# A change to a kernel

A Trainium2 kernel in raw Bass. Each change is traced through the code before it is run; then its result is given, and at the end why.

## The inputs

From the reference program:

~~~python
D_MODEL = 1024
BATCH = 1
SEQ = 256
DEPTH = 2
CONV_WIDTH = D_MODEL // 2
CONV_K = 3
N_HEADS = 8
QK_NOPE_DIM = 64
QK_ROPE_DIM = 32
V_HEAD_DIM = 64
QK_HEAD_DIM = QK_NOPE_DIM + QK_ROPE_DIM
Q_LORA_RANK = 256
KV_LORA_RANK = 128
ROPE_THETA = 10000.0
Q_BLOCK = 128
N_BRANCHES = 2
IN_COLS = 3 * CONV_WIDTH + Q_LORA_RANK + KV_LORA_RANK + QK_ROPE_DIM + N_BRANCHES * D_MODEL
N_EXPERTS = 16
N_GROUPS = 4
EXPERTS_PER_GROUP = N_EXPERTS // N_GROUPS
TOP_K = 2
D_EXPERT = 256
D_SHARED = 256
EPS = 1e-6
kernel_name = "hybrid_conv_mla_grouped_moe_adaln_encoder"
_drawn_inputs = setup_inputs
def setup_inputs(seed: int = 0) -> dict:
    key = jax.random.key(seed)
    ks = jax.random.split(key, 32)
    f32 = jnp.float32
    def nrm(k, shape, fan_in, mult=1.0):
        return jax.random.normal(k, shape, f32) * (mult * fan_in ** -0.5)
    def gain(k, shape):
        return 1.0 + 0.02 * jax.random.normal(k, shape, f32)
    x = jax.random.normal(ks[0], (BATCH, SEQ, D_MODEL), f32)
    c = jax.random.normal(ks[1], (BATCH, D_MODEL), f32)
    offset = jax.random.randint(ks[2], (BATCH, 1), 0, SEQ, dtype=jnp.int32)
    positions = jnp.broadcast_to(jnp.arange(SEQ, dtype=jnp.int32)[None, :], (BATCH, SEQ)) + offset
    L = DEPTH
    return {
        'x': x,
        'c': c,
        'positions': positions,
        'w_ada': nrm(ks[3], (L, D_MODEL, 6 * D_MODEL), D_MODEL, 0.5),
        'b_ada': 0.01 * jax.random.normal(ks[4], (L, 6 * D_MODEL), f32),
        'g_mix': gain(ks[5], (L, D_MODEL)),
        'g_ffn': gain(ks[6], (L, D_MODEL)),
        'w_in': nrm(ks[7], (L, D_MODEL, IN_COLS), D_MODEL),
        'conv_w': nrm(ks[8], (L, CONV_K, CONV_WIDTH), CONV_K),
        'g_q_a': gain(ks[9], (L, Q_LORA_RANK)),
        'w_uq': nrm(ks[10], (L, Q_LORA_RANK, N_HEADS * QK_HEAD_DIM), Q_LORA_RANK),
        'g_kv_a': gain(ks[11], (L, KV_LORA_RANK)),
        'w_ukv': nrm(ks[12], (L, KV_LORA_RANK, N_HEADS * (QK_NOPE_DIM + V_HEAD_DIM)), KV_LORA_RANK),
        'g_qn': gain(ks[13], (L, QK_HEAD_DIM)),
        'g_kn': gain(ks[14], (L, QK_HEAD_DIM)),
        'w_conv_out': nrm(ks[15], (L, CONV_WIDTH, D_MODEL), CONV_WIDTH),
        'w_attn_out': nrm(ks[16], (L, N_HEADS * V_HEAD_DIM, D_MODEL), N_HEADS * V_HEAD_DIM),
        'w_o': nrm(ks[17], (L, D_MODEL, D_MODEL), D_MODEL),
        'w_router': nrm(ks[18], (D_MODEL, N_EXPERTS), D_MODEL),
        'b_router': 0.01 * jax.random.normal(ks[19], (N_EXPERTS,), f32),
        'w_e_gate': nrm(ks[20], (L, N_EXPERTS, D_MODEL, D_EXPERT), D_MODEL),
        'w_e_up': nrm(ks[21], (L, N_EXPERTS, D_MODEL, D_EXPERT), D_MODEL),
        'w_e_down': nrm(ks[22], (L, N_EXPERTS, D_EXPERT, D_MODEL), D_EXPERT),
        'w_s_gate': nrm(ks[23], (L, D_MODEL, D_SHARED), D_MODEL),
        'w_s_up': nrm(ks[24], (L, D_MODEL, D_SHARED), D_MODEL),
        'w_s_down': nrm(ks[25], (L, D_SHARED, D_MODEL), D_SHARED),
    }
def setup_inputs(seed=0):
    import zlib
    import numpy as np
    out = dict(_drawn_inputs(seed))
    spreads = {}
    factors = {'g_q_a': 8.0, 'g_kv_a': 5.121, 'g_qn': 8.0, 'g_kn': 8.0}
    for name, (base, spread) in spreads.items():
        noise = np.random.default_rng([zlib.crc32(name.encode()), seed]).standard_normal(out[name].shape)
        drawn = base * np.exp(spread * noise) if base else spread * noise
        out[name] = __import__('jax').numpy.asarray(drawn.astype(out[name].dtype))
    for name, factor in factors.items():
        out[name] = (out[name] * factor).astype(out[name].dtype)
    return out
~~~

## The kernel

This version passes the check below. Parts that the changes do not touch are left out, as marked.

~~~python
from contextlib import ExitStack
import numpy as np
import concourse.bass as bass
from concourse import mybir
from concourse.alu_op_type import AluOpType as ALU
ACT = mybir.ActivationFunctionType
AX = mybir.AxisListType
F32 = mybir.dt.float32
BF16 = mybir.dt.bfloat16
I32 = mybir.dt.int32
F32R = mybir.dt.float32r
P = 128
EPS = 1e-6
ROPE_THETA = 10000.0
BANK = 512
SLOTS = 64
HIGH_BITS = -4096
# ... lines 18 to 20 left out
    def __init__(self, sem, per_layer=1):
        self.sem, self.per_layer = sem, per_layer
    def __call__(self, layer, n=1):
        return self.sem, layer * self.per_layer + n
def trunk(nc, x, c, positions, w_ada, b_ada, g_mix, g_ffn, w_in, conv_w, g_q_a, w_uq, g_kv_a, w_ukv,
          g_qn, g_kn, w_conv_out, w_attn_out, w_o, w_router, b_router, w_e_gate, w_e_up, w_e_down,
          w_s_gate, w_s_up, w_s_down, out):
    _, S, D = x.shape
    L = w_in.shape[0]
    CW = w_conv_out.shape[1]
    QR, KR = w_uq.shape[1], w_ukv.shape[1]
    E, F = w_e_gate.shape[1], w_e_gate.shape[3]
    DH = g_qn.shape[1]
    NH = w_uq.shape[2] // DH
    VD = w_attn_out.shape[1] // NH
    ND = w_ukv.shape[2] // NH - VD
# ... lines 37 to 40 left out
    T = S // P
    C = D // P
    NB = CW // P
    LAT = QR + KR + RD
    QB = QR // P
    PAIRS = E // 2
# ... lines 47 to 49 left out
    ITERS = EXTRAS // 2
# ... lines 51 to 54 left out
    assert (S, D, CW, QR, KR, F, E, NH, DH, VD) == (256, 1024, 512, 256, 128, 256, 16, 8, 96, 64)
# ... lines 56 to 58 left out
    o_gb = o_ga + D
    with ExitStack() as ctx:
        def sb(name, shape, dt=F32):
            return ctx.enter_context(nc.sbuf_tensor(name, shape, dt))
        def signal(name, per_layer=1):
            return Signal(ctx.enter_context(nc.semaphore(name)), per_layer)
        ring = sb("ring", [P, RING, CHUNK])
        w_lat = sb("w_lat", [P, QB * NH * DH + NH * (ND + VD)])
        uq_sb = w_lat[:, 0:QB * NH * DH].rearrange("p (k n) -> p k n", k=QB)
        ukv_sb = w_lat[:, QB * NH * DH:]
        sdown_sb = sb("sdown_sb", [P, FC, D])
        router_sb = sb("router_sb", [P, C, E])
        x_sb = sb("x_sb", [P, T, D])
        gate_rows = sb("gate_rows", [P, 2, D])
        ada_row = sb("ada_row", [P, BANK])
        ada_bias = sb("ada_bias", [P, 2, BANK])
# ... lines 75 to 91 left out
        pos_i = sb("pos_i", [P, T], I32)
# ... lines 93 to 104 left out
        combine = sb("combine", [P, T, E])
        lengths = sb("lengths", [P, E])
# ... lines 107 to 112 stand in the diff
        hT = sb("hT", [P, C, S])
        hT_end = nc.sbuf_base
        work = sb("work", [P, 17928])
        work_end = nc.sbuf_base
        def over(name, start, shape):
            nc.sbuf_base = start
            t = nc.alloc_sbuf_tensor(name, shape, F32R)
            nc.sbuf_base = work_end
            return t
        def work_address(a):
            return work_end - 4 * (17928 - a)
        def part(a, *shape):
            n = int(np.prod(shape))
            names = "abcd"[:len(shape)]
            v = work[:, a:a + n]
            if len(shape) == 1:
                return v
            return v.rearrange(f"p ({' '.join(names)}) -> p {' '.join(names)}",
                               **{k: s for k, s in zip(names, shape)})
        xn = part(0, T, D)
        merged = part(0, C, S)
        cc_tmp = part(2048, 2, BANK)
        u = part(3072, NB, S + 2)
        yc = part(4104, NB, S)
        qk = part(5128, T, 2, NH, DH)
        sq = part(8200, 2 * NH, DH)
        lat_n = part(8200, T, QR + KR)
        ada_acc = part(3072, 4 * BANK)
        v_sb = part(9736, T, NH, VD)
        qkT = part(10760, 2, 2, S)
        tanh_b = part(11784, C, S)
        oT = part(13832, NH // 2, S)
        probs = part(14856, 2, T, S)
        rot_tmp = part(14856, 4, 2 * NH, HALF)
        probsT = part(15880, 2, T, S)
        latT = part(15880, QB + 1, S)
        tanh_a = part(16904, 2, BANK)
        unused = part(16904, T, QR + KR)
        angle = part(11784, 3, T, 2, HALF)
        rows = part(13832, P)
        c_rows = part(14200, P)[0:C, :]
# ... lines 154 to 162 stand in the diff
        s_tanh = part(16384, FC, S)
        s_act = part(16896, FC, S)
        aT = part(17408, FC, P)
        router_out = part(17664, S)
        x_masked = part(8192, T, D)
        x_low = over("x_low", work_address(0), [P, T, D])
        x_high = over("x_high", hT_end - 4 * C * S, [P, T, D])
        listing = part(4096, 2048)
# ... lines 171 to 180 left out
        onehot_x = over("onehot_x", work_address(4096 + 1024), [P, T, 2, SLOTS])
        weighted_x = listing[:, 1280:1536].rearrange("p (t e s) -> p t e s", t=T, e=2)
        psum = ctx.enter_context(nc.psum_tensor("psum", [P, 8, BANK], F32))
# ... lines 184 to 214 left out
        xnT_ready = signal("x_turned", 8)
# ... lines 216 to 222 left out
        up_psum = signal("up_projections_in_psum", 2 * T)
# ... lines 224 to 264 left out
        s_down_psum = signal("shared_down_issued")
        gather_psum = signal("gathered_in_psum", 2 * C)
# ... lines 267 to 274 stand in the diff
        aT_psum = signal("expert_act_turned", PAIRS)
        aT_ready = signal("aT_ready", PAIRS)
# ... lines 277 to 282 stand in the diff
        extras_ready = signal("extras_listed")
        x_loaded_w = signal("extra_weights_loaded")
# ... lines 285 to 287 left out
        x_turned = signal("extra_onehot_turned")
# ... lines 289 to 294 left out
        x_aT_psum = signal("extra_act_turned")
        x_aT = signal("extra_aT_ready")
# ... lines 297 to 302 stand in the diff
            number[key] = len(chunks)
            chunks.append((pieces, freed_by))
        def ada_chunks(s, parts=range(4)):
            w = w_ada[s // 3, :, (s % 3) * 4 * BANK:(s % 3 + 1) * 4 * BANK].rearrange("(c p) n -> p c n", p=P)
# ... lines 307 to 312 left out
        for l in range(L):
# ... lines 314 to 318 left out
            in_chunk(l, "ga0", o_ga, BANK, unit_psum(l, 12))
            ada_chunks(3 * l + 1, [0])
            in_chunk(l, "ga1", o_ga + BANK, BANK, unit_psum(l, 14))
            ada_chunks(3 * l + 1, [1, 2])
            in_chunk(l, "gb0", o_gb, BANK, unit_psum(l, 16))
            ada_chunks(3 * l + 1, [3])
            in_chunk(l, "gb1", o_gb + BANK, BANK, unit_psum(l, 18))
# ... lines 326 to 328 left out
            for i in range(2):
                chunk((f"wo{i}", l), [(C, 0, 0, w_o[l, :, i * BANK:(i + 1) * BANK].rearrange("(c p) n -> p c n", p=P))],
# ... lines 331 to 335 left out
            for i in range(PAIRS + 1):
                for part_no in range(2 if i < PAIRS else 0):
                    rows_of = slice(part_no * D // 2, (part_no + 1) * D // 2)
# ... lines 339 to 346 left out
            for k in range(3):
                chunk(("extra", l, k), [], moe_psum(l))
# ... lines 349 to 368 left out
        def _(sp):
            sp.wait_ge(c_loaded.sem, 16)
            def load_pair(l, j):
                slots = [ring[:, number["extra", l, k] % RING, :] for k in range(3)]
                for k in range(2):
                    e = sp.value_load(extra_expert[0:1, bass.ds(2 * j + k, 1)], min_val=0, max_val=E - 1)
                    dst = slots[k].rearrange("p (c n) -> p c n", c=C)
                    for at, w in ((0, w_e_gate), (F, w_e_up)):
                        sp.dma_start(dst[:, :, at:at + F], w[l, bass.ds(e, 1)].rearrange("e (c p) n -> p (e c) n", p=P)) \
                            .then_inc(x_loaded_w.sem, 16)
                    dst = slots[2].rearrange("p (k n) -> p k n", k=2 * FC)
                    sp.dma_start(dst[:, k * FC:(k + 1) * FC, :],
                                 w_e_down[l, bass.ds(e, 1)].rearrange("e (c p) n -> p (e c) n", p=P)) \
                        .then_inc(x_loaded_w.sem, 16)
            def load_first_extras(l):
                for k in range(3):
                    sp.wait_ge(*chunks[number["extra", l, k] - RING][1])
                sp.wait_ge(*extras_ready(l))
                listed = sp.value_load(n_extras[0:1, 0:1], min_val=0, max_val=EXTRAS)
                with sp.If(listed > 0):
                    load_pair(l, 0)
                return listed
            def load_further_extras(l, listed):
                before = sp.value_load(passes_before[0:1, 0:1], min_val=0, max_val=L * ITERS)
                with sp.Fori(1, ITERS) as j:
                    with sp.If(listed > 2 * j):
                        sp.wait_ge(x_free.sem, j + before + 1)
                        load_pair(l, j)
            for n, (pieces, _) in enumerate(chunks):
# ... lines 398 to 402 left out
                if n >= RING and pieces:
                    sp.wait_ge(*chunks[n - RING][1])
                for rows, a, at, src in pieces:
                    width = src.shape[2]
                    dst = ring[:, n % RING, :].rearrange("p (k n) -> p k n", k=rows)[:, a:a + src.shape[1], at:at + width]
                    sp.dma_start(dst, src).then_inc(slot_loaded[n % RING].sem, 16)
                if n == 0:
                    sp.dma_start(x_sb[:, :, :], x[0].rearrange("(t p) d -> p t d", p=P)).then_inc(x_loaded.sem, 16)
                if n == 1:
                    sp.wait_ge(params_loaded.sem, 16 * (9 + T))
# ... lines 413 to 419 stand in the diff
                        if l:
                            sp.wait_ge(*s_down_psum(l - 1))
                        sp.dma_start(sdown_sb[:, :, :], w_s_down[l].rearrange("(c p) n -> p c n", p=P)) \
                            .then_inc(sdown_loaded.sem, 16)
            load_further_extras(L - 1, listed)
            sp.wait_ge(*moe_added(L - 1))
            sp.dma_start(out[0].rearrange("(t p) d -> p t d", p=P), x_sb[:, :, :]).then_inc(out_stored.sem, 16)
            sp.wait_ge(out_stored.sem, 16)
        @block.gpsimd
        def _(gp):
# ... lines 430 to 438 left out
            gp.affine_select(out=tri[:, :], in_=tri[:, :], compare_op=ALU.is_gt, fill=0.0, base=0,
# ... lines 440 to 451 left out
            def gates(l, which):
# ... lines 453 to 456 left out
                for j in range(2):
                    q = 32 * (first + j)
                    ins = gp.partition_broadcast(gate_rows[:, which, j * BANK:(j + 1) * BANK], ada_row[q:q + 1, :], P)
# ... lines 460 to 472 left out
        def _(act):
            def load_bias(s):
                if s >= 2:
                    act.wait_ge(*ada_row_ready(0, s - 1))
                for j in range(4):
                    a = ((s % 3) * 4 + j) * BANK
                    act.dma_start(ada_bias[32 * j:32 * j + 32, s % 2, :],
                                  b_ada[s // 3, a:a + BANK].partition_broadcast(32)) \
# ... lines 481 to 483 left out
            nc.scalar.activation(c_tmp[:, 0, :], psum[:, 5, 0:C], ACT.Tanh, scale=0.5) \
# ... lines 485 to 501 left out
            def mod_columns(s, bank):
                act.wait_ge(*ada_turned(0, s + 1))
                src = psum[:, bank, :].rearrange("p (b j r) -> p j b r", b=4, r=32)[:, :, :, 0]
                nc.scalar.activation(mod_cols[:, (s // 3) % 2, s % 3, :].rearrange("p (j b) -> p j b", b=4), src,
                                     ACT.Identity).then_inc(mod_ready.sem, 1)
# ... lines 507 to 518 left out
            def modulate_half(l, which):
                act.wait_ge(*gain_ready(l, which + 1))
                for b in range(2):
                    act.wait_ge(*xnT_ready(l, 4 * which + b + 1))
                    for k in range(2):
                        q = 2 * b + k
                        ins = nc.scalar.activation(hT[:, q, :], psum[:, 3 + b, k * S:(k + 1) * S], ACT.Identity,
                                                   bias=sh_of(l, which)[:, q:q + 1],
                                                   scale=gain[:, l % 2, which, q:q + 1])
# ... lines 528 to 533 left out
            for l in range(L):
# ... lines 535 to 537 left out
                for t in range(T):
                    act.wait_ge(*lat_psum(l, t + 1))
                    nc.scalar.activation(unused[:, t, 0:QR], psum[:, 2 + t, 0:QR], ACT.Square,
                                         accum_out=sumsq[:, t, 0:1])
                    nc.scalar.activation(unused[:, t, QR:], psum[:, 2 + t, QR:QR + KR], ACT.Square,
                                         accum_out=sumsq[:, t, 1:2]).then_inc(lat_squares.sem, 1)
                def copy_cc(j):
                    act.wait_ge(*unit_psum(l, 2 * j + 1))
                    nc.scalar.activation(cc_tmp[:, j, :], psum[:, 0, :], ACT.Identity).then_inc(cc_ready.sem, 1)
# ... lines 547 to 555 left out
                for n, (t, what, bank) in enumerate(((0, "q", 2), (0, "kv", 4), (1, "q", 6), (1, "kv", 2))):
                    act.wait_ge(*up_psum(l, n + 1))
# ... lines 558 to 562 left out
                    else:
                        src = psum[:, bank:bank + 2, :].rearrange("p b (h d) -> p (b h) d", d=ND + VD)
                        nc.scalar.activation(qk[:, t, 1, :, 0:ND], src[:, :, 0:ND], ACT.Identity)
                        nc.scalar.activation(v_sb[:, t, :, :], src[:, :, ND:], ACT.Identity) \
# ... lines 567 to 574 left out
                def copy_ya(j):
                    act.wait_ge(*unit_psum(l, 7 + j))
                    nc.scalar.activation(merged[:, 2 * j:2 * j + 2, :].rearrange("p c s -> p (c s)"),
                                         psum[:, j % 2, :], ACT.Identity, scale=0.5).then_inc(ya_ready.sem, 1)
                def tanh_unit(n):
                    act.wait_ge(*unit_psum(l, n + 1))
                    if n < 14:
# ... lines 582 to 584 left out
                        nc.scalar.activation(tanh_a[:, j % 2, :], psum[:, n % 2, :], ACT.Tanh, scale=0.5) \
                            .then_inc(ga_tanh.sem, 1)
                    else:
                        j = n - 14
                        nc.scalar.activation(tanh_b[:, 2 * j:2 * j + 2, :].rearrange("p c s -> p (c s)"),
                                             psum[:, n % 2, :], ACT.Tanh, scale=0.5).then_inc(gb_tanh.sem, 1)
# ... lines 591 to 597 left out
                def copy_qkT(h):
# ... lines 599 to 601 left out
                    nc.scalar.activation(qkT[0:DH, h % 2].rearrange("p a s -> p (a s)"), psum[0:DH, 2, :],
                                         ACT.Identity).then_inc(qkT_ready.sem, 1)
                copy_qkT(0)
                for h in range(NH):
# ... lines 606 to 610 left out
                    for t in range(T):
                        ins = nc.scalar.activation(probs[:, h % 2, t, :], psum[:, 4 + h % 2, t * S:(t + 1) * S], ACT.Exp,
                                                   bias=bias_m[:, h % 2, t:t + 1], scale=SCALE,
                                                   accum_out=denom[:, h % 2, t:t + 1])
# ... lines 615 to 622 left out
                    nc.scalar.activation(probsT[:, h % 2].rearrange("p a s -> p (a s)"), psum[:, 6, :],
                                         ACT.Identity).then_inc(pT_ready.sem, 1)
# ... lines 625 to 630 left out
                nc.scalar.activation(router_out[0:E, :], psum[0:E, 5, 0:S], ACT.Identity).then_inc(router_copied.sem, 1)
                act.wait_ge(*routerT_psum(l))
                nc.scalar.activation(r_small[:, 0, :], psum[:, 6, 0:T * E], ACT.Exp, scale=-1.0) \
                    .then_inc(router_exp.sem, 1)
                act.wait_ge(*s_gate_psum(l))
                nc.scalar.activation(s_tanh.rearrange("p c s -> p (c s)"), psum[:, 4, :], ACT.Tanh, scale=0.5) \
# ... lines 637 to 639 left out
                nc.scalar.activation(x_high[:, :, :], x_masked, ACT.Identity).then_inc(high_ready.sem, 1)
                for n in range(0, 2 * C, 2):
                    half, q = divmod(n, C)
                    act.wait_ge(*gather_psum(l, n + 1))
# ... lines 644 to 656 stand in the diff
                        nc.scalar.activation(e_tanh[:, i % 2, :], psum[:, 4 + i % 2, 0:F], ACT.Tanh, scale=0.5) \
                            .then_inc(tanh_ready.sem, 1)
                    if i >= 1:
# ... lines 660 to 666 stand in the diff
                with act.Fori(0, ITERS) as j:
                    with act.If(listed > 2 * j):
                        act.wait_ge(x_gathered.sem, j + before + 1)
                        for q in range(0, C, 2):
                            ins = nc.scalar.activation(hE[:, q, 0:2, :].rearrange("p e s -> p (e s)"),
                                                       psum[:, 4 + q % 2, (q // 2) * P:(q // 2 + 1) * P],
                                                       ACT.Identity, bias=sh_of(l, 1)[:, q:q + 1],
# ... lines 674 to 680 stand in the diff
                        act.wait_ge(x_aT_psum.sem, j + before + 1)
# ... lines 682 to 688 stand in the diff
            def link(ins):
                step[0] += 1
# ... lines 691 to 734 left out
            def norm_x(l, which):
                ve.wait_ge(*x_squares(l, which + 1))
                mean_squares(l, 5 if which else 1, [(mean_sq[:, 0:T], sumsq[:, :, 0], D)])
# ... lines 738 to 740 left out
            def add_bias(s, bank):
                ve.wait_ge(*(ada_in_psum(s // 3, s % 3) if s % 3 else ada_products_done(s // 3, 4)))
                ve.wait_ge(bias_loaded[s % 2].sem, 64 * (s // 2 + 1))
                if s:
# ... lines 745 to 747 left out
                    elif s % 3 == 2:
# ... lines 749 to 774 left out
            for l in range(L):
# ... lines 776 to 896 left out
                def add_gated(which, sig, order, done, first=0):
                    ve.wait_ge(*gate_ready(l, which + 1))
                    for n, (t, half) in enumerate(order):
# ... lines 900 to 903 left out
                        link(nc.vector.tensor_tensor(tmp, psum[:, 2 * t + half, :],
                                                     gate_rows[:, which, half * BANK:(half + 1) * BANK], ALU.mult))
# ... lines 906 to 920 left out
                nc.vector.tensor_scalar(x_masked.bitcast(I32), xn.bitcast(I32), HIGH_BITS, None, ALU.bitwise_and) \
                    .then_inc(masked_ready.sem, 1)
                ve.wait_ge(*masked_ready(l))
                nc.vector.tensor_tensor(x_low[:, :, :], xn, x_masked, ALU.subtract).then_inc(low_ready.sem, 1)
# ... lines 925 to 931 left out
                def first_ranks(values, groups, n, rank):
# ... lines 933 to 937 left out
                    nc.vector.tensor_tensor(a, vj, vi, ALU.is_gt)
# ... lines 939 to 983 left out
                for n in range(1, 2 * C, 2):
                    half, q = divmod(n, C)
                    ve.wait_ge(*gather_psum(l, n + 1))
# ... lines 987 to 996 stand in the diff
                    for k in range(2):
                        nc.vector.memset(run_sums[k][:, 0:LEAD], 0.0)
                    link(nc.vector.tensor_tensor(f3, lengths[:, :].unsqueeze(2).broadcast_to([P, E, GROUPS - 1]),
                                                 count_up[:, 1:GROUPS].unsqueeze(1).broadcast_to([P, E, GROUPS - 1]),
                                                 ALU.is_gt))
# ... lines 1002 to 1039 left out
                for i in range(PAIRS + 1):
                    if i == 2:
                        list_extras()
                    if i < PAIRS:
                        ve.wait_ge(*tanh_ready(l, i + 1))
                        a = e_act[:, i % 2, :]
                        link(nc.vector.scalar_tensor_tensor(out=a, in0=e_tanh[:, i % 2, :], scalar=1.0,
                                                            in1=psum[:, 4 + i % 2, 0:F], op0=ALU.add, op1=ALU.mult))
                        nc.vector.scalar_tensor_tensor(out=a, in0=a, scalar=0.5, in1=psum[:, 4 + i % 2, F:2 * F],
# ... lines 1049 to 1055 stand in the diff
                with ve.Fori(0, ITERS) as j:
                    with ve.If(listed > 2 * j):
                        for t in range(T):
# ... lines 1059 to 1062 left out
                        ve.wait_ge(x_onehot.sem, j + before + 1)
# ... lines 1064 to 1068 left out
                        ve.wait_ge(x_gathered.sem, j + before + 1)
                        for q in range(1, C, 2):
                            ins = nc.vector.tensor_scalar(hE[:, q, 0:2, :].rearrange("p e s -> p (e s)"),
                                                          psum[:, 4 + q % 2, (q // 2) * P:(q // 2 + 1) * P],
# ... lines 1073 to 1078 stand in the diff
                            .then_inc(x_act1.sem, 1)
                        ve.wait_ge(x_act1.sem, j + before + 1)
                        nc.vector.scalar_tensor_tensor(out=e_act[:, 0, :], in0=e_act[:, 0, :], scalar=0.5,
# ... lines 1082 to 1088 stand in the diff
        def _(pe):
            def turn(dst, src):
                return nc.tensor.transpose(dst, src, ident[0:src.shape[0], 0:src.shape[0]])
            def ada_products(s, bank):
                for i in range(4):
                    pe.wait_ge(*loaded(("ada", s, i)))
                    w = slot(("ada", s, i), 2)
                    for k in range(2):
                        q = 2 * i + k
                        for j in range(4):
                            ins = nc.tensor.matmul(psum[32 * j:32 * j + 32, bank, :], c_act[:, q, :],
                                                   w[:, k, j * BANK:(j + 1) * BANK], start=q == 0, stop=q == C - 1)
                    ins.then_inc(ada_products_done.sem, 1)
            def ada_reduce(s, bank):
                pe.wait_ge(*ada_scaled(s // 3, 4 * (s % 3)))
                for j in range(4):
                    ins = nc.tensor.matmul(psum[32 * j:32 * j + 32, bank, :], ones_f[:, :],
                                           ada_acc[:, j * BANK:(j + 1) * BANK], start=True, stop=True)
# ... lines 1107 to 1153 left out
            for l in range(L):
# ... lines 1155 to 1176 left out
                def up_q(t, bank):
# ... lines 1178 to 1181 left out
                    ins.then_inc(up_psum.sem, 1)
                def up_kv(t, bank):
# ... lines 1184 to 1186 left out
                    ins.then_inc(up_psum.sem, 1)
# ... lines 1188 to 1262 left out
                for half in range(2):
                    if half:
                        ada_reduce(3 * l + 2, 4)
                    pe.wait_ge(*loaded((f"wo{half}", l)))
                    w = slot((f"wo{half}", l), C)
                    for t in range(T):
                        for q in range(C):
                            ins = nc.tensor.matmul(psum[:, 2 * t + half, :], merged[:, q, t * P:(t + 1) * P], w[:, q, :],
                                                   start=q == 0, stop=q == C - 1)
                        ins.then_inc(mix_psum.sem, 1)
                        if half and t == 0:
# ... lines 1274 to 1313 left out
                for t in range(T):
                    for half in range(2):
                        for q in range(FC):
                            ins = nc.tensor.matmul(psum[:, 2 * t + half, :], s_act[:, q, t * P:(t + 1) * P],
                                                   sdown_sb[:, q, half * BANK:(half + 1) * BANK],
# ... lines 1319 to 1324 left out
                for n in range(2 * C):
                    half, q = divmod(n, C)
                    if n >= 4:
                        pe.wait_ge(*(hE_act if n % 2 == 0 else hE_dve)(l, (n - 4) // 2 + 1))
                    for t in range(T):
                        for part_x in (x_high, x_low):
                            ins = nc.tensor.matmul(psum[:, 4 + n % 4, :], part_x[:, t, q * P:(q + 1) * P],
                                                   onehot[:, t, half * 8:half * 8 + 8, :]
                                                   .rearrange("p e s -> p (e s)"),
                                                   start=t == 0 and part_x is x_high,
                                                   stop=t == T - 1 and part_x is x_low)
                    ins.then_inc(gather_psum.sem, 1)
                pe.wait_ge(*weighted_ready(l))
                for b in range(4):
                    pe.wait_ge(*(hE_act if b % 2 == 0 else hE_dve)(l, (2 * C - 4 + b) // 2 + 1))
                    for k in range(2):
                        for t in range(T):
                            j = 2 * b + k
# ... lines 1343 to 1354 stand in the diff
                        for m in range(C // 2):
                            q = part_no * C // 2 + m
# ... lines 1357 to 1360 left out
                        ins.then_inc(gu_psum.sem, 1)
                def turn_act(i):
# ... lines 1363 to 1368 stand in the diff
                def down(i):
                    pe.wait_ge(*loaded(("down", l, i)))
                    pe.wait_ge(*aT_ready(l, i + 1))
# ... lines 1372 to 1377 stand in the diff
                                ins = nc.tensor.matmul(psum[k * SLOTS:(k + 1) * SLOTS, 7 - half, :],
                                                       aT[:, q, k * SLOTS:(k + 1) * SLOTS],
                                                       w[:, k * FC + q, half * BANK:(half + 1) * BANK],
# ... lines 1381 to 1393 stand in the diff
                        gate_up(i)
                    if 1 <= i <= PAIRS:
# ... lines 1396 to 1398 left out
                    if 1 <= i <= PAIRS:
# ... lines 1400 to 1404 left out
                before = pe.value_load(passes_before[0:1, 0:1], min_val=0, max_val=L * ITERS)
                first = number["extra", l, 0]
                with pe.Fori(0, ITERS) as j:
                    with pe.If(listed > 2 * j):
                        pe.wait_ge(x_onehot.sem, j + before + 1)
                        for q in range(C):
                            for t in range(T):
                                for part_x in (x_high, x_low):
                                    ins = nc.tensor.matmul(psum[:, 4 + q % 2, (q // 2) * P:(q // 2 + 1) * P],
                                                           part_x[:, t, q * P:(q + 1) * P],
                                                           onehot_x[:, t].rearrange("p e s -> p (e s)"),
                                                           start=t == 0 and part_x is x_high,
                                                           stop=t == T - 1 and part_x is x_low)
                        ins.then_inc(x_gathered.sem, 1)
                        pe.wait_ge(x_weighted.sem, j + before + 1)
                        for t in range(T):
                            ins = turn(psum[:, 6, t * P:(t + 1) * P], weighted_x[:, t].rearrange("p e s -> p (e s)"))
                        ins.then_inc(x_turned.sem, 1)
                        pe.wait_ge(x_tokens_act.sem, j + before + 1)
                        pe.wait_ge(x_tokens_dve.sem, j + before + 1)
                        pe.wait_ge(x_loaded_w.sem, j * F_LOADED + before * F_LOADED + F_LOADED)
# ... lines 1426 to 1431 left out
                        pe.wait_ge(x_act.sem, j + before + 1)
# ... lines 1433 to 1435 left out
                        pe.wait_ge(x_aT.sem, j + before + 1)
                        w = ring[:, (first + 2) % RING, :].rearrange("p (k n) -> p k n", k=2 * FC)
                        for half in range(2):
                            for q in range(FC):
                                for k in range(2):
                                    ins = nc.tensor.matmul(psum[k * SLOTS:(k + 1) * SLOTS, 4 + half, :],
                                                           aT[:, q, k * SLOTS:(k + 1) * SLOTS],
# ... lines 1443 to 1455 stand in the diff
        "w_ukv", "g_qn", "g_kn", "w_conv_out", "w_attn_out", "w_o", "w_router", "b_router", "w_e_gate", "w_e_up",
        "w_e_down", "w_s_gate", "w_s_up", "w_s_down"]
# ... lines 1458 to 1471 left out
~~~

## The check

Each version is built for the chip and then run in the instruction-level simulator with its race detector on. The run must end, and the outputs must be finite and agree with the reference within bounds. A version can fail by a data race, a semaphore race, a deadlock, NaN or inf, wrong values, a read of memory that it has not written, or a refusal by the build. The simulator fills memory that was never written with NaN and refuses most reads of bytes that still belong to an earlier tile.

## Change 1, to the kernel above

~~~diff
--- before.py
+++ after.py
@@ -107,6 +107,7 @@
         slot_x = sb("slot_x", [P, T, EXTRAS])
         combine_x = sb("combine_x", [P, T, EXTRAS])
         extra_expert = sb("extra_expert", [P, EXTRAS], I32)
+        slot_weight = sb("slot_weight", [P, PAIRS + 1])
         n_extras = sb("n_extras", [P, 1], I32)
         passes_before = sb("passes_before", [P, 1], I32)
         passes_f = sb("passes_f", [P, 2 + ITERS])
@@ -154,9 +155,13 @@
         ids_i = part(14000, SLOTS).bitcast(I32)
         count_i = part(14100, E + 1).bitcast(I32)
         onehot = over("onehot", work_address(2048), [P, T, E, SLOTS])
-        y = part(2048, D)
         weighted = part(4096, T, E, SLOTS)
-        combT = part(6144, PAIRS, S)
+        combT = over("combT", work_address(6144), [P, PAIRS, S])
+        y = w_lat[:, 0:D]
+        y_masked = w_lat[:, D:2 * D]
+        y_high = over("y_high", work_address(2048), [P, D])
+        y_low = over("y_low", work_address(2048 + D), [P, D])
+        squashed = w_lat[:, 0:2 * PAIRS * P].rearrange("p (j s) -> p j s", j=PAIRS)
         hE = part(8192, C, E, SLOTS)
         e_tanh = part(16384, 2, F)
         e_act = part(16896, 2, F)
@@ -267,8 +272,8 @@
         hE_act = signal("gathered_by_scalar", C)
         hE_dve = signal("gathered_by_vector", C)
         combT_psum = signal("weighted_turned", 4)
-        combT_act = signal("combT_by_scalar", 2)
-        combT_dve = signal("combT_by_vector", 2)
+        weights_read = signal("slot_weights_ready", 4)
+        combT_ready = signal("combT_ready", 4)
         gu_psum = signal("gate_up_in_psum", 2 * PAIRS)
         tanh_ready = signal("expert_tanh_ready", PAIRS)
         act_ready = signal("expert_act_ready", PAIRS)
@@ -277,6 +282,9 @@
         down_psum = signal("down_in_psum", 2 * PAIRS)
         y_act = signal("y_by_scalar", PAIRS)
         y_dve = signal("y_by_vector", PAIRS)
+        y_masked_ready = signal("y_masked", PAIRS)
+        y_high_ready = signal("y_high_ready", PAIRS)
+        y_low_ready = signal("y_low_ready", PAIRS)
         added_psum = signal("added_to_tokens", PAIRS)
         moe_psum = signal("moe_out_in_psum")
         moe_added = signal("moe_added", 1)
@@ -297,6 +305,11 @@
         x_down = signal("extra_down")
         x_y_act = signal("extra_y_by_scalar")
         x_y_dve = signal("extra_y_by_vector")
+        x_weights = signal("extra_slot_weights_ready")
+        x_combT = signal("extra_combT_ready")
+        x_y_masked = signal("extra_y_masked")
+        x_y_high = signal("extra_y_high_ready")
+        x_y_low = signal("extra_y_low_ready")
         x_free = signal("extra_pass_done")
         chunks, number = [], {}
         def chunk(key, pieces, freed_by):
@@ -413,7 +426,7 @@
                 for l in range(L):
                     if n == number["cc", l]:
                         if l:
-                            sp.wait_ge(*up_psum(l - 1, 2 * T))
+                            sp.wait_ge(*moe_psum(l - 1))
                         sp.dma_start(uq_sb, w_uq[l].rearrange("(c p) n -> p c n", p=P)).then_inc(latw_loaded.sem, 16)
                         sp.dma_start(ukv_sb, w_ukv[l]).then_inc(latw_loaded.sem, 16)
                     if n == number["shared", l]:
@@ -644,13 +657,21 @@
                     nc.scalar.activation(hE[:, q, half * 8:half * 8 + 8, :].rearrange("p e s -> p (e s)"),
                                          psum[:, 4 + n % 4, :], ACT.Identity, bias=sh_of(l, 1)[:, q:q + 1],
                                          scale=gain[:, l % 2, 1, q:q + 1]).then_inc(hE_act.sem, 1)
-                for b in range(0, 4, 2):
+                for b in range(4):
                     act.wait_ge(*combT_psum(l, b + 1))
-                    nc.scalar.activation(combT[:, 2 * b:2 * b + 2, :].rearrange("p j s -> p (j s)"),
-                                         psum[:, 4 + b, :], ACT.Identity).then_inc(combT_act.sem, 1)
-                def copy_y(i):
+                    for k in range(2):
+                        ins = nc.scalar.activation(squashed[:, 2 * b + k, :], psum[:, 4 + b, k * S:(k + 1) * S],
+                                                   ACT.Identity, accum_out=slot_weight[:, 2 * b + k:2 * b + k + 1])
+                    ins.then_inc(weights_read.sem, 1)
+                act.wait_ge(*weights_read(l, 4))
+                def weight_y(i):
                     act.wait_ge(*down_psum(l, 2 * i + 1))
-                    nc.scalar.activation(y[:, 0:BANK], psum[:, 7, :], ACT.Identity).then_inc(y_act.sem, 1)
+                    if i:
+                        act.wait_ge(*y_low_ready(l, i))
+                    nc.scalar.activation(y[:, 0:BANK], psum[:, 7, :], ACT.Identity, scale=slot_weight[:, i:i + 1]) \
+                        .then_inc(y_act.sem, 1)
+                    act.wait_ge(*y_masked_ready(l, i + 1))
+                    nc.scalar.activation(y_high[:, :], y_masked, ACT.Identity).then_inc(y_high_ready.sem, 1)
                 for i in range(PAIRS + 1):
                     if i < PAIRS:
                         act.wait_ge(*gu_psum(l, 2 * i + 2))
@@ -660,7 +681,7 @@
                         act.wait_ge(*aT_psum(l, i))
                         nc.scalar.activation(aT.rearrange("p c s -> p (c s)"), psum[:, 6, 0:FC * P], ACT.Identity) \
                             .then_inc(aT_ready.sem, 1)
-                        copy_y(i - 1)
+                        weight_y(i - 1)
                 act.wait_ge(*extras_ready(l))
                 listed = act.value_load(n_extras[0:1, 0:1], min_val=0, max_val=EXTRAS)
                 before = act.value_load(passes_before[0:1, 0:1], min_val=0, max_val=L * ITERS)
@@ -674,7 +695,8 @@
                                                        scale=gain[:, l % 2, 1, q:q + 1])
                         ins.then_inc(x_tokens_act.sem, 1)
                         act.wait_ge(x_turned.sem, j + before + 1)
-                        nc.scalar.activation(combT[:, 0, :], psum[:, 6, 0:S], ACT.Identity)
+                        nc.scalar.activation(squashed[:, 0, :], psum[:, 6, 0:S], ACT.Identity,
+                                             accum_out=slot_weight[:, PAIRS:]).then_inc(x_weights.sem, 1)
                         act.wait_ge(x_gu.sem, j + before + 1)
                         nc.scalar.activation(e_tanh[:, 0, :], psum[:, 7, 0:F], ACT.Tanh, scale=0.5) \
                             .then_inc(x_tanh.sem, 1)
@@ -682,7 +704,11 @@
                         nc.scalar.activation(aT.rearrange("p c s -> p (c s)"), psum[:, 6, 0:FC * P],
                                              ACT.Identity).then_inc(x_aT.sem, 1)
                         act.wait_ge(x_down.sem, j + before + 1)
-                        nc.scalar.activation(y[:, 0:BANK], psum[:, 4, :], ACT.Identity).then_inc(x_y_act.sem, 1)
+                        act.wait_ge(x_weights.sem, j + before + 1)
+                        nc.scalar.activation(y[:, 0:BANK], psum[:, 4, :], ACT.Identity,
+                                             scale=slot_weight[:, PAIRS:]).then_inc(x_y_act.sem, 1)
+                        act.wait_ge(x_y_masked.sem, j + before + 1)
+                        nc.scalar.activation(y_high[:, :], y_masked, ACT.Identity).then_inc(x_y_high.sem, 1)
         @block.vector
         def _(ve):
             step = [0]
@@ -987,10 +1013,10 @@
                     nc.vector.tensor_scalar(hE[:, q, half * 8:half * 8 + 8, :].rearrange("p e s -> p (e s)"),
                                             psum[:, 4 + n % 4, :], gain[:, l % 2, 1, q:q + 1],
                                             sh_of(l, 1)[:, q:q + 1], ALU.mult, ALU.add).then_inc(hE_dve.sem, 1)
-                for b in range(1, 4, 2):
+                for b in range(4):
                     ve.wait_ge(*combT_psum(l, b + 1))
-                    nc.vector.tensor_copy(combT[:, 2 * b:2 * b + 2, :].rearrange("p j s -> p (j s)"),
-                                          psum[:, 4 + b, :]).then_inc(combT_dve.sem, 1)
+                    nc.vector.tensor_scalar(combT[:, 2 * b:2 * b + 2, :].rearrange("p j s -> p (j s)"),
+                                            psum[:, 4 + b, :], 0.0, None, ALU.is_gt).then_inc(combT_ready.sem, 1)
                 def list_extras():
                     f3 = flags.rearrange("p (e g) -> p e g", e=E)
                     link(nc.vector.tensor_scalar(lengths[:, :], lengths[:, :], 1.0 / SLOTS, None, ALU.mult))
@@ -1049,7 +1075,17 @@
                                                        op0=ALU.mult, op1=ALU.mult).then_inc(act_ready.sem, 1)
                     if i >= 1:
                         ve.wait_ge(*down_psum(l, 2 * i))
-                        nc.vector.tensor_copy(y[:, BANK:], psum[:, 6, :]).then_inc(y_dve.sem, 1)
+                        ve.wait_ge(*weights_read(l, 4))
+                        nc.vector.tensor_scalar(y[:, BANK:], psum[:, 6, :], slot_weight[:, i - 1:i], None, ALU.mult) \
+                            .then_inc(y_dve.sem, 1)
+                        ve.wait_ge(*y_dve(l, i))
+                        ve.wait_ge(*y_act(l, i))
+                        if i >= 2:
+                            ve.wait_ge(*y_high_ready(l, i - 1))
+                        nc.vector.tensor_scalar(y_masked.bitcast(I32), y.bitcast(I32), HIGH_BITS, None,
+                                                ALU.bitwise_and).then_inc(y_masked_ready.sem, 1)
+                        ve.wait_ge(*y_masked_ready(l, i))
+                        nc.vector.tensor_tensor(y_low[:, :], y, y_masked, ALU.subtract).then_inc(y_low_ready.sem, 1)
                 ve.wait_ge(*extras_ready(l))
                 listed = ve.value_load(n_extras[0:1, 0:1], min_val=0, max_val=EXTRAS)
                 before = ve.value_load(passes_before[0:1, 0:1], min_val=0, max_val=L * ITERS)
@@ -1073,6 +1109,9 @@
                                                           gain[:, l % 2, 1, q:q + 1], sh_of(l, 1)[:, q:q + 1],
                                                           ALU.mult, ALU.add)
                         ins.then_inc(x_tokens_dve.sem, 1)
+                        ve.wait_ge(x_turned.sem, j + before + 1)
+                        nc.vector.tensor_scalar(combT[:, 0, :], psum[:, 6, 0:S], 0.0, None, ALU.is_gt) \
+                            .then_inc(x_combT.sem, 1)
                         ve.wait_ge(x_tanh.sem, j + before + 1)
                         nc.vector.scalar_tensor_tensor(out=e_act[:, 0, :], in0=e_tanh[:, 0, :], scalar=1.0,
                                                        in1=psum[:, 7, 0:F], op0=ALU.add, op1=ALU.mult) \
@@ -1082,7 +1121,15 @@
                                                        in1=psum[:, 7, F:2 * F], op0=ALU.mult, op1=ALU.mult) \
                             .then_inc(x_act.sem, 1)
                         ve.wait_ge(x_down.sem, j + before + 1)
-                        nc.vector.tensor_copy(y[:, BANK:], psum[:, 5, :]).then_inc(x_y_dve.sem, 1)
+                        ve.wait_ge(x_weights.sem, j + before + 1)
+                        nc.vector.tensor_scalar(y[:, BANK:], psum[:, 5, :], slot_weight[:, PAIRS:], None, ALU.mult) \
+                            .then_inc(x_y_dve.sem, 1)
+                        ve.wait_ge(x_y_dve.sem, j + before + 1)
+                        ve.wait_ge(x_y_act.sem, j + before + 1)
+                        nc.vector.tensor_scalar(y_masked.bitcast(I32), y.bitcast(I32), HIGH_BITS, None,
+                                                ALU.bitwise_and).then_inc(x_y_masked.sem, 1)
+                        ve.wait_ge(x_y_masked.sem, j + before + 1)
+                        nc.vector.tensor_tensor(y_low[:, :], y, y_masked, ALU.subtract).then_inc(x_y_low.sem, 1)
                 ve.wait_ge(*moe_psum(l))
                 add_gated(1, moe_psum, [(t, h) for t in range(T) for h in range(2)], moe_added)
         @block.tensor
@@ -1343,12 +1390,14 @@
                             ins = turn(psum[:, 4 + b, k * S + t * P:k * S + (t + 1) * P],
                                        weighted[:, t, 2 * j:2 * j + 2, :].rearrange("p e s -> p (e s)"))
                     ins.then_inc(combT_psum.sem, 1)
+                def turned_read(b):
+                    pe.wait_ge(*weights_read(l, b + 1))
+                    pe.wait_ge(*combT_ready(l, b + 1))
                 def gate_up(i):
                     if i >= 2:
                         pe.wait_ge(*act_ready(l, i - 1))
-                    elif i == 0:
-                        pe.wait_ge(*combT_act(l, 2))
-                        pe.wait_ge(*combT_dve(l, 2))
+                    else:
+                        turned_read(i)
                     for part_no in range(2):
                         pe.wait_ge(*loaded(("gu", l, i, part_no)))
                         w = ring[:, number["gu", l, i, part_no] % RING, :].rearrange("p (k c n) -> p k c n", k=2, n=BANK)
@@ -1363,6 +1412,8 @@
                     pe.wait_ge(*act_ready(l, i + 1))
                     if i:
                         pe.wait_ge(*y_dve(l, i))
+                    else:
+                        turned_read(2)
                     for q in range(FC):
                         ins = turn(psum[:, 6, q * P:(q + 1) * P], e_act[:, i % 2, q * P:(q + 1) * P])
                     ins.then_inc(aT_psum.sem, 1)
@@ -1372,6 +1423,8 @@
                     w = slot(("down", l, i), 2 * FC)
                     if i:
                         pe.wait_ge(*y_act(l, i))
+                    else:
+                        turned_read(3)
                     for half in range(2):
                         for q in range(FC):
                             for k in range(2):
@@ -1381,13 +1434,14 @@
                                                        start=q == 0, stop=q == FC - 1)
                         ins.then_inc(down_psum.sem, 1)
                 def add_tokens(i):
-                    pe.wait_ge(*y_act(l, i + 1))
-                    pe.wait_ge(*y_dve(l, i + 1))
+                    pe.wait_ge(*y_high_ready(l, i + 1))
+                    pe.wait_ge(*y_low_ready(l, i + 1))
                     for t in range(T):
                         for half in range(2):
-                            ins = nc.tensor.matmul(psum[:, 2 * t + half, :], combT[:, i, t * P:(t + 1) * P],
-                                                   y[:, half * BANK:(half + 1) * BANK], start=False,
-                                                   stop=i == PAIRS - 1)
+                            for part_y in (y_high, y_low):
+                                ins = nc.tensor.matmul(psum[:, 2 * t + half, :], combT[:, i, t * P:(t + 1) * P],
+                                                       part_y[:, half * BANK:(half + 1) * BANK], start=False,
+                                                       stop=i == PAIRS - 1 and part_y is y_low)
                     ins.then_inc(added_psum.sem, 1)
                 for i in range(PAIRS + 2):
                     if i < PAIRS:
@@ -1443,13 +1497,15 @@
                                                            w[:, k * FC + q, half * BANK:(half + 1) * BANK],
                                                            start=q == 0, stop=q == FC - 1)
                         ins.then_inc(x_down.sem, 1)
-                        pe.wait_ge(x_y_act.sem, j + before + 1)
-                        pe.wait_ge(x_y_dve.sem, j + before + 1)
+                        pe.wait_ge(x_combT.sem, j + before + 1)
+                        pe.wait_ge(x_y_high.sem, j + before + 1)
+                        pe.wait_ge(x_y_low.sem, j + before + 1)
                         for t in range(T):
                             for half in range(2):
-                                ins = nc.tensor.matmul(psum[:, 2 * t + half, :], combT[:, 0, t * P:(t + 1) * P],
-                                                       y[:, half * BANK:(half + 1) * BANK], start=False,
-                                                       stop=True, skip_group_check=True)
+                                for part_y in (y_high, y_low):
+                                    ins = nc.tensor.matmul(psum[:, 2 * t + half, :], combT[:, 0, t * P:(t + 1) * P],
+                                                           part_y[:, half * BANK:(half + 1) * BANK], start=False,
+                                                           stop=True, skip_group_check=True)
                         ins.then_inc(x_free.sem, 1)
                 turn(psum[:, 4, 0:P], ident[:, :]).then_inc(moe_psum.sem, 1)
 _INS = ["x", "c", "positions", "w_ada", "b_ada", "g_mix", "g_ffn", "w_in", "conv_w", "g_q_a", "w_uq", "g_kv_a",
~~~

### Trace

1. Hunks in order.
- `slot_weight` [P, 9] fp32 added.
- `combT` becomes F32R at work 6144; `y`, `y_masked` move to `w_lat[:, 0:1024]`, `[1024:2048]`; `y_high`, `y_low` F32R at work 2048 and 3072; `squashed` is `w_lat[:, 0:2048]` viewed as `j=PAIRS`.
- `combT_act/dve` replaced by `weights_read`, `combT_ready` (4 per layer); three y signals and five x signals added.
- SP: the `w_lat` reload waits on `moe_psum(l - 1)`.
- ScalarE: reads banks 4..7 into `squashed` with `accum_out`; `weight_y`; the extras pass reads bank 6 with `accum_out`.
- VectorE: reads banks 4..7 with `is_gt` into `combT`; scales y, masks, subtracts; the same in extras, reading bank 6.
- TensorE: `turned_read(b)` in `gate_up`, `turn_act`, `down`; `add_tokens` and the extras use `y_high`, `y_low`.

2. Shapes. `w_lat` has 2·8·96 + 8·128 = 2560 columns, so 2048 fits. `squashed`: 2·8·128 = 2048, j = 8, s = 256 = S, matching `psum[:, 4 + b, k * S:(k + 1) * S]`. `slot_weight` columns 0..7 come from `2 * b + k`, column 8 from the extras. `y_high` and `y_low` cover work 2048..4095, exactly the `onehot` range (2·16·64 = 2048), below `weighted` and `listing` at 4096. `slot_weight` itself takes 36 bytes per partition. All views are in bounds.

3. Operand legality. `is_gt` has one PSUM input and writes F32R into SBUF; `x_low` is already a VectorE F32R write. `combT`, `y_high` and `y_low` are all F32R in the new matmuls, as `x_high` and `onehot` are in the gather. The pointer scalar `slot_weight[:, i - 1:i]` is SBUF fp32 [P, 1]. `y` and `y_masked` both start at partition 0. No printed operand breaks a stated rule.

4. Who reads the turned banks. TensorE increments `combT_psum` once per b, after four transposes into `psum[:, 4 + b]`. Before the change ScalarE ran `range(0, 4, 2)` (banks 4, 6) and VectorE `range(1, 4, 2)` (banks 5, 7), so each bank had one reader. Now both loop over `range(4)`.
- b = 0, layer 0: ScalarE waits `combT_psum >= 1`, reads bank 4 columns 0:256, then 256:512. VectorE waits `combT_psum >= 1` and reads `psum[:, 4 + b, :]`, bank 4, all 512 columns, all 128 partitions.
- b = 2: both are released at value 3 onto bank 6.
- b = 3: both are released at value 4 onto bank 7.
Does any line order one reader after the other? VectorE's loop holds only `ve.wait_ge(*combT_psum(l, b + 1))`; its `weights_read` wait comes later, in the pair loop. ScalarE's loop waits only on `combT_psum`, and ScalarE never waits on `combT_ready`. Both loops stand whole in the diff. Earlier waits cannot order them, as `weights_read` and `combT_ready` are first incremented inside these loops. The Trainium skill, "PSUM — Partial Sum Buffer", states that two different engines on one bank and quadrant at once raise a collision, a ScalarE read against a VectorE read included, with wrong data for the readers. The finding is four unordered two-engine accesses to one bank per layer, first on bank 4 in layer 0.

5. Extras pass, bank 6. ScalarE waits `x_turned >= j + before + 1` and reads `psum[:, 6, 0:S]`; VectorE now waits on the same value and reads the same bytes. VectorE's `x_weights` wait stands after this read, so the conflict of step 4 repeats whenever `listed > 0`. The later overwrite of bank 6 by the aT turn follows `pe.wait_ge(x_act...)`; `x_act` comes from a VectorE op issued after the `is_gt`, behind `x_tanh`.

6. TensorE reuse of banks. The old `gate_up(0)` waited for all four banks. Now `gate_up(0)` waits b = 0 (bank 4), `gate_up(1)` b = 1 (bank 5), `turn_act(0)` b = 2 (bank 6), `down(0)` b = 3 (bank 7; bank 6 was covered by `turn_act(0)` and `aT_ready`). Each wait names both readers. `combT[:, i]` for i up to 7 is covered, since `down(0)` needs `combT_ready(l, 4)` before any `add_tokens`.

7. `squashed` against `y`. ScalarE's `act.wait_ge(*weights_read(l, 4))` precedes every `weight_y`; VectorE waits on the same value before writing `y[:, BANK:]`, and `y_masked` follows that. The scale operands in `slot_weight` are complete by the same wait. In the extras, `squashed[:, 0, :]` overwrites `y[:, 0:256]`; the last reader is the `y_low` subtract, which `add_tokens(7)` waits for before TensorE increments `x_turned`. For j ≥ 1 the `x_y_low` wait plays that role.

8. The y chain. Pair 0: ScalarE writes `y[:, 0:512]` (`y_act` 1), VectorE `y[:, 512:]` (`y_dve` 1), then the mask (1), then `y_high` (1) and `y_low` (1). Pair 3: ScalarE waits `y_low_ready(l, 3)`; VectorE, at i = 4, waits `y_high_ready(l, 3)` before rewriting `y_masked`. Pair 7 ends every count at 8 = PAIRS. VectorE's rewrite of `y[:, BANK:]` against its own earlier subtract lies behind `down_psum(l, 2 * i)`, with the `e_act` ops between. Are `y_high` and `y_low` rewritten while `add_tokens(i - 1)` still reads them? That depends on where `add_tokens` stands relative to `down`; lines 1396 to 1400 decide it and are not fully printed.

9. Cycles. ScalarE in trip i runs tanh(i), the aT copy for i − 1, then blocks on `y_masked_ready(l, i)`. VectorE in trip i needs tanh(i), `down_psum(l, 2i)` and `y_act(l, i)`, all issued before that block. `y_high_ready(l, i - 1)` came one trip earlier. No cycle forms in the printed lines.

10. `w_lat` reload. `moe_psum` is incremented by TensorE's last turn, behind the `y_high` and `y_low` waits, so every use of `y`, `y_masked` and `squashed` has ended. The extras' weight loads must be issued before SP blocks there; lines 398 to 402 are left out. The first `squashed` write follows the up-projections by many TensorE signals.

11. Values. Each slot row of the turned `weighted` has at most one non-zero, so its row sum is the weight and `is_gt 0` gives the one-hot; empty slots get weight 0. High plus low restores y. Whether `accum_out` starts from zero is left open here, though the weights in `slot_weight` rely on it.

12. Weighing. Step 4 is the first fault: ScalarE and VectorE are released by the same `combT_psum` value onto bank 4 with nothing between them, on every schedule, in layer 0. Step 5 repeats it later, and the `y_high` reuse of step 8 stays only possible and comes afterwards. The remaining doubt is whether the detector counts a read against a read. The forecast is a PSUM bank conflict, reported as a data race.

Verdict before the run: it fails with a data race (chance of passing: 17 in 100).

### Result

The version failed with a data race.

~~~text
PsumBankConflict: PSUM bank conflict (core 0): Activation READ(psum) and the earlier DVE READ(psum) both use PSUM bank 4, partitions 0-31, and nothing orders them: the earlier instruction is DVE instruction #231 and engine Activation is only synchronized with DVE instructions through #228.
Prior Instruction I-1794 : DVE TensorScalarPtr wait:S[weighted_turned]>=1 out=[dt.float32r@combT_set:[[2048, 128], [1, 512]]] in=[dt.float32@psum_set+2048:[[4096, 128], [1, 512]], 0] op0=AluOpType.is_gt reverse0=False op1=AluOpType.bypass reverse1=False apply_transpose=False is_tensor_scalar_addr=False is_scalar_tensor_tensor=False is_tensor_tensor_scan=False negate_second_output=False  update:S[combT_ready]++1
Current Instruction I-904 : ACT Activation wait:S[weighted_turned]>=1 out=[dt.float32@w_lat_set:[[2560, 128], [1, 256]], dt.float32@slot_weight_set:[[9, 128], [1, 1]]] in=[dt.float32@psum_set+2048:[[4096, 128], [1, 256]], 0, 1, 0] func=ActivationFunctionType.Identity 
~~~

## Trying a fix

Step 4 found it: ACT I-904 and the earlier DVE I-1794 (#231) both start at `weighted_turned` >= 1 and read bank 4, with Activation synchronized only through #228. `weights_read`, signalled after ScalarE's reads, can release VectorE; `x_weights` does so at step 5's bank 6.

~~~diff
--- before.py
+++ after.py
@@ -1016,4 +1016,5 @@
                 for b in range(4):
                     ve.wait_ge(*combT_psum(l, b + 1))
+                    ve.wait_ge(*weights_read(l, b + 1))
                     nc.vector.tensor_scalar(combT[:, 2 * b:2 * b + 2, :].rearrange("p j s -> p (j s)"),
                                             psum[:, 4 + b, :], 0.0, None, ALU.is_gt).then_inc(combT_ready.sem, 1)
@@ -1111,4 +1112,5 @@
                         ins.then_inc(x_tokens_dve.sem, 1)
                         ve.wait_ge(x_turned.sem, j + before + 1)
+                        ve.wait_ge(x_weights.sem, j + before + 1)
                         nc.vector.tensor_scalar(combT[:, 0, :], psum[:, 6, 0:S], 0.0, None, ALU.is_gt) \
                             .then_inc(x_combT.sem, 1)
~~~

Each VectorE read of a turned bank now follows ScalarE's last read of it, in the main loop and in the extras. ScalarE waits only on TensorE before those signals, so no cycle arises, and no count changes. Remaining risks are hidden ones: SP's earlier-placed wait on `moe_psum` against further extra loads, the reuse of `y_high`, and `accum_out` values. The old `y` needed the same reuse order, so a pass is likelier. Chance of passing: 77 in 100.

The patched version passed the check.

The pass confirms that the two added waits cure the fault in the simulator; the patched version was not run on a chip. VectorE gives up reading a bank before or beside ScalarE. The extras hunk was not tested alone. The forecast's "ScalarE waits only on TensorE before those signals" is too wide: `act.wait_ge(*y_masked_ready(l, i + 1))` waits on a VectorE signal and precedes the extras pass, where `x_weights` is signalled. VectorE gives that signal before it reaches the new `x_weights` wait, so it closes no cycle. Its point on `y_high` guessed at left-out lines.

## Why change 1 failed

The Trainium skill, "PSUM — Partial Sum Buffer", gives the rule: two engines may not use one bank and quadrant at once, read against read included. On a chip, by that page, overlapping reads end the run with status 1004, and the readers mostly get wrong data. Before the change no order was needed: ScalarE's loop took even b and VectorE's odd b, so each turned bank had one reader.

The trace in hindsight. Step 4 decided it. One clause of step 8 is false: the `e_act` ops do not always lie between VectorE's subtract and its next write of `y[:, BANK:]`, because they stand under `if i < PAIRS` and the last trip, i = 8, has none. This did not bear on the fault.

The result settles the doubt of step 12: the detector counts a read against a read. Steps 8 and 10 rested on left-out lines, and step 11 left `accum_out` open. The patched version leaves those lines as they were and passed, so no fault showed there in the simulator on this run. What is printed does not say whether `listed` exceeded 0, so how far the extras pass of step 5 and the weight loads of step 10 were exercised stays open.

To carry over. When a change adds a ScalarE or VectorE access to a PSUM bank that the other engine also uses in the same quadrant, check that one access is ordered behind the other's completion, by a direct wait or through a chain of waits; a shared wait on TensorE's signal orders neither, and two reads collide too.
